# Bidirectional chunked RWKV scan block with gated mixing, feed-forward and final normalisation

A Trainium2 kernel in raw Bass, and a series of changes to it. Each change is traced through the code, then its result is given.

The kernel normalises and transposes 1152 tokens, then runs eight passes of a pair loop, one per pair of heads. In each pass TensorE fills banks 0 to 2 with 18 groups of three column thirds, the scalar and vector engines empty them (counted in `ev["A"]` and `ev["D"]`), and a chunked scan in two directions uses banks 4 to 7 in the lines printed. The sync engine loads weight blocks into a ring of four and sends `cv`, `gat`, `sfin` and `rt` to DRAM, each with its own completion semaphore. After the loop the pool engine reloads the results into memory that the pair loop used, and the mix, output projection, squared-ReLU feed-forward and final norm follow. Order between engines, and between dependent vector or scalar instructions of one engine, comes from explicit semaphore counts; `Chain.step` adds an increment and `Chain.settle` waits for it.

## The inputs

The reference program's inputs, by name, type and shape:

~~~text
x_prompt: float32 [1, 128, 1024]
x_sample: float32 [1, 1024, 1024]
state_rwkv_fwd: float32 [1, 1, 16, 64, 64]
state_rwkv_bwd: float32 [1, 1, 16, 64, 64]
c: float32 [1, 1024]
c_ctx: float32 [1024]
norm1_g: float32 [1, 1024]
norm2_g: float32 [1, 1024]
w_ada: float32 [1, 1024, 6144]
b_ada: float32 [1, 6144]
w_in: float32 [1, 1024, 8576]
w0: float32 [1, 2, 1024]
w2: float32 [1, 2, 64, 1024]
a0: float32 [1, 2, 1024]
a2: float32 [1, 2, 64, 1024]
g2: float32 [1, 128, 1024]
k_k: float32 [1, 1024]
k_a: float32 [1, 1024]
r_k: float32 [1, 16, 64]
lnx_w: float32 [1, 1024]
lnx_b: float32 [1, 1024]
conv_w: float32 [1, 3, 1024]
w_pa: float32 [1, 1024, 1024]
w_pb: float32 [1, 1024, 1024]
w_o: float32 [1, 1024, 1024]
w_ff1: float32 [1, 1024, 4096]
w_ff2: float32 [1, 4096, 1024]
final_norm_g: float32 [1024]
~~~

## The kernel

This version passes the check below. Parts that the changes do not touch are left out, as marked.

~~~python
from contextlib import ExitStack
import concourse.bass as bass
from concourse import mybir
F32 = mybir.dt.float32
BF16 = mybir.dt.bfloat16
ALU = mybir.AluOpType
ACT = mybir.ActivationFunctionType
P = 128
D = 1024
KT = D // P
LAT, CTX = 1024, 128
T = LAT + CTX
G = 3
GN = T // G
C = 128
NC_LAT = LAT // C
NC = T // C
PAIRS = 8
HD = 64
ROW = 64
FFQ = 4
WAVE = 6
CH_PAIR = 65
RING = 4
LEVELS = 6
EPS = 1e-6
LNX_EPS = 64e-5
DECAY = 0.6065306597126334
N_ADA_FIRST = 16
N_PRO = N_ADA_FIRST + 3
PAIR_BLOCKS = 12
# ... lines 32 to 35 left out
N_BLOCKS = N_FF0 + FFQ * 2 * KT
PK_W2, PK_A2, PK_G2, PK_ST, PK_VEC = 0, 256, 512, 640, 768
V_W0, V_A0, V_KK, V_KA, V_RK, V_LNW, V_LNB, V_CONV, N_VEC = 0, 2, 4, 5, 6, 7, 8, 9, 12
PK = PK_VEC + N_VEC
K_ID, K_BO, K_ONE, K_LM, K_M1, K_GM, K_CM = 0, 128, 256, 384, 384 + 12 * 128, 384 + 14 * 128, 384 + 18 * 128
K_ALL = K_CM + T
GROUPS = [("r", "A"), ("k", "A"), ("v", "A"), ("w0", "A"), ("a0", "A"), ("w1", "A"), ("a1", "A"), ("ks", "D"),
          ("cc", "A"), ("ch", "D"), ("cb", "D"), ("za", "A"), ("zb", "A"),
          ("bon", "A"), ("vt", "D"), ("mu", "D"), ("var", "A"), ("g2", "D")]
GI = {n: i for i, (n, _) in enumerate(GROUPS)}
N_EV = {e: G * sum(1 for _, x in GROUPS if x == e) for e in "AD"}
def emptied(g, cg):
    e = GROUPS[g][1]
    return e, G * sum(1 for _, x in GROUPS[:g] if x == e) + cg + 1
def chunk(d, j):
    return j if d == 0 or j == NC_LAT else NC_LAT - 1 - j
class Chain:
    def __init__(self, eng, sem):
        self.eng, self.sem, self.n, self.base, self.per = eng, sem, 0, 0, 0
    def step(self, ins):
        ins.then_inc(self.sem, 1)
        self.n += 1
    def settle(self):
        self.eng.wait_ge(self.sem, self.base + self.n)
    def enter(self, it, per):
        self.start, self.per = self.n, per
        self.base = it * per
    def leave(self, times):
        assert self.n - self.start == self.per, (self.n - self.start, self.per)
        self.n = self.start + times * self.per
        self.base = 0
def flow_step(nc, xs, xp, wblocks, pack, vecs, csil_in, consts, gfin, y_out, yp_out, st_out):
    ctx = ExitStack()
    with ctx:
        def sem(name):
            return ctx.enter_context(nc.semaphore(name))
        def scratch(name, n=KT):
            return nc.dram_tensor(name, [n, P, T], F32, kind="Internal").ap()
        xt_d, xa_d, xb_d, ga_d, gb_d = (scratch(n) for n in ("xt_d", "xa_d", "xb_d", "ga_d", "gb_d"))
        banks = [ctx.enter_context(nc.psum_tensor(f"bank{i}", [P, 512], F32)) for i in range(8)]
        def sb(st, name, shape, dt=F32):
            return st.enter_context(nc.sbuf_tensor(name, shape, dt))
        ring = [sb(ctx, f"ring{s}", [P, KT, P]) for s in range(RING)]
        ident = sb(ctx, "ident", [P, P])
        bones = sb(ctx, "bones", [P, P])
        ones = sb(ctx, "ones", [P, P])
        mods = sb(ctx, "mods", [P, 48, 2])
        csil = sb(ctx, "csil", [P, KT, 2])
        eps_t = sb(ctx, "eps_t", [P, 2])
        vec = sb(ctx, "vec", [P, 48 + 16])
        mul1 = sb(ctx, "mul1", [P, KT, 2])
        mul2 = sb(ctx, "mul2", [P, KT, 2])
        hgt1 = sb(ctx, "hgt1", [P, KT, 2])
        mark_all = ExitStack()
        pair_st = mark_all
        xn = sb(pair_st, "xn", [P, KT, T])
        wl = sb(pair_st, "wl", [P, T])
        al = sb(pair_st, "al", [P, T])
        gl = sb(pair_st, "gl", [P, T])
# ... lines 95 to 113 left out
        kds = sb(pw, "kds", [P, T])
        vp = sb(pw, "vp", [P, NC, 2, P])
        ar = [sb(pw, f"ar{d}", [P, NC, 2, C]) for d in range(2)]
        kp = [[sb(pw, f"kp{d}{h}", [P, T]) for h in range(2)] for d in range(2)]
        bp = [[sb(pw, f"bp{d}{h}", [P, T]) for h in range(2)] for d in range(2)]
        mid = [sb(pw, f"mid{d}", [P, NC]) for d in range(2)]
        emid = [sb(pw, f"emid{d}", [P, NC]) for d in range(2)]
        gstep = [sb(pw, f"gstep{d}", [P, NC]) for d in range(2)]
        yf, yb = kt, kk
        sfin = sb(pw, "sfin", [P, 2, HD])
        tmpst = ExitStack()
        thw = [sb(tmpst, f"thw{d}", [P, T]) for d in range(2)]
        tha = [sb(tmpst, f"tha{d}", [P, T]) for d in range(2)]
        cum = sb(tmpst, "cum", [P, T])
        en = sb(tmpst, "en", [P, T])
        tmp = sb(tmpst, "tmp", [P, T])
        cct = sb(tmpst, "cct", [P, T])
        cv = sb(tmpst, "cv", [P, T])
        gat = sb(tmpst, "gat", [P, T])
        tmpst.close()
        gmat = [[[sb(pw, f"gmat{q}{d}{h}", [P, 4, P]) for h in range(2)] for d in range(2)] for q in range(2)]
        tt = [[sb(pw, f"tt{q}{d}", [P, 2, P]) for d in range(2)] for q in range(2)]
        tm = [sb(pw, f"tm{d}", [P, 2, P]) for d in range(2)]
        p1 = [sb(pw, f"p1{d}", [P, 2, P]) for d in range(2)]
        tok = [[sb(pw, f"tok{q}{d}", [P, 2, P]) for d in range(2)] for q in range(2)]
        urp = [sb(pw, f"urp{d}", [P, 2, P]) for d in range(2)]
        up = [sb(pw, f"up{d}", [P, 2, P]) for d in range(2)]
        state = [[sb(pw, f"state{d}{q}", [P, P]) for q in range(2)] for d in range(2)]
        snew = [sb(pw, f"snew{d}", [P, P]) for d in range(2)]
        pw.close()
        pair_st.close()
        fin = ExitStack()
        xa = sb(fin, "xa", [P, KT, T])
        xb = sb(fin, "xb", [P, KT, T])
        mix = sb(fin, "mix", [P, KT, T])
        x2 = sb(fin, "x2", [P, KT, T])
        gts = sb(fin, "gts", [P, 2, 2, T])
        xts = sb(fin, "xts", [P, 2, T])
        xn2, hid = xb, mix
        sq2 = gts[:, :, 0, :]
        rs2 = gts[:, 0, 1, :]
        mtmp = sb(fin, "mtmp", [P, GN])
        yo = xa[:, :, :].rearrange("p k t -> p (k t)")
        gf = sb(fin, "gf", [P, D])
        squares = hid[:, :, :].rearrange("p k t -> p (k t)")
        fss = sb(fin, "fss", [P, NC, 2])
        frs = sb(fin, "frs", [P, NC])
        fin.close()
        names = """x_in cst_in mask_in pro_full pro_act pro_dve xt_out0 xt_out1 cst_ok ss_ok rs_a1 xnrm_ok csil_a csil_ok ada1_full
            zero_ok lora_ok pk_in pj_full half_ok ada_full ada_ok kksq_ok nrms_ok lw_ok exp_ok prod_ok yc_ok
            ysq_ok s0_ok gram_full gram_ok tok_full tok_ok tt0_ok p1_full p1_ok dt_full tt_ok tr_full tm_ok
            ur_full ur_ok u_full u_ok sy_full s_ok y_ok sf_ok xb_out xa_out ga_out sf_out act_chain dve_chain
            pool_chain ab_in gt_in xt_in o_full o_free mix_ok sq_ok sum_full rs_a2 n2_ok h_ok
            fin_full fin_sq fin_sum fin_std fin_free fin_out gf_in""".split()
        S = {n: ctx.enter_context(nc.semaphore(n)) for n in names}
        w_full = [ctx.enter_context(nc.semaphore(f"w_full{s}")) for s in range(RING)]
        ev = {e: ctx.enter_context(nc.semaphore(f"emptied_by_{e}")) for e in "AD"}
        PJ = G * len(GROUPS)
        NS = 2 * (NC - 1)
        NL = 2 * LEVELS
        MIX_FILLS, WO_FILLS = 6 * KT, 3 * KT
        def upto(g):
            return emptied(GI[g], G - 1)[1]
        def s_n(j, d):
            return 2 * (j if j < NC_LAT else j - 1) + d + 1
        def kinds(cg):
            a, b = cg * GN, (cg + 1) * GN
            return [(a, min(b, LAT), 0)] + ([(LAT, b, 1)] if b > LAT else [])
        def cols(cg):
            return slice(cg * GN, (cg + 1) * GN)
        def diag(x):
            return x.rearrange("p h v -> p (h v)").rearrange("p (x v) -> p x v", v=HD)[:, 0::3, :]
        def heads(x):
            return x.rearrange("p (h v) -> p h v", h=2)
        block = ctx.enter_context(nc.Block())
        @block.sync
        def _(sp):
            def load(b, slot):
                sp.dma_start(ring[slot][:], wblocks[b]).then_inc(w_full[slot], 16)
            for dst, k in ((ident, K_ID), (bones, K_BO), (ones, K_ONE)):
                sp.dma_start(dst[:], consts[:, k:k + P]).then_inc(S["cst_in"], 16)
            sp.dma_start(csil[:], csil_in).then_inc(S["cst_in"], 16)
            sp.dma_start(vec[:], vecs).then_inc(S["cst_in"], 16)
            for i in range(NC_LAT):
                sp.dma_start(x0[:, i, :], xs[i * P:(i + 1) * P, :]).then_inc(S["x_in"], 16)
            sp.dma_start(x0[:, NC_LAT, :], xp).then_inc(S["x_in"], 16)
            for b in range(RING):
                load(b, b)
            sp.dma_start(cst[:], consts[:, K_LM:]).then_inc(S["mask_in"], 16)
            for b in range(RING, N_PRO + RING):
                if b - RING < N_ADA_FIRST:
                    sp.wait_ge(S["ada1_full"], b - RING + 1)
                else:
                    sp.wait_ge(S["pro_full"], 2 * G * KT + G * (b - RING - N_ADA_FIRST + 1))
                load(b, b % RING)
            order = ["r", "k", "v", "cc", "ch", "cb", "za", "zb"]
            with sp.Fori(0, PAIRS) as p:
                sp.dma_start(pk[:], pack[p]).then_inc(S["pk_in"], 16)
                for k in range(RING, PAIR_BLOCKS + RING):
                    if k - RING < len(order):
                        sp.wait_ge(S["pj_full"], PJ * p + G * (GI[order[k - RING]] + 1))
                    else:
                        sp.wait_ge(S["ada_full"], 4 * p + k - RING - len(order) + 1)
                    load(PAIR_BLOCKS * p + (N_PAIR0 + k), (N_PAIR0 + k) % RING)
                    if k == RING + 6:
                        sp.wait_ge(ev["D"], N_EV["D"] * p + upto("cb"))
                        sp.dma_start(xb_d[p], cv[:]).then_inc(S["xb_out"], 16)
                        sp.wait_ge(ev["A"], N_EV["A"] * p + upto("za"))
                        sp.dma_start(ga_d[p], gat[:]).then_inc(S["ga_out"], 16)
                sp.wait_ge(ev["A"], N_EV["A"] * p + upto("zb"))
                sp.dma_start(gb_d[p], gat[:]).then_inc(S["ga_out"], 16)
                sp.wait_ge(S["sf_ok"], 4 * p + 4)
                for d in range(2):
                    sp.dma_start(st_out[d, p], sfin[:, d, :]).then_inc(S["sf_out"], 16)
                sp.wait_ge(ev["D"], N_EV["D"] * p + upto("g2"))
                sp.dma_start(xa_d[p], rt[:]).then_inc(S["xa_out"], 16)
            with sp.Fori(0, (N_BLOCKS - N_MIX0 - RING) // RING) as i:
                for s in range(RING):
                    sp.wait_ge(S["o_full"], G * RING * i + G * (s + 1))
                    load(RING * i + (N_MIX0 + RING + s), (N_MIX0 + s) % RING)
        @block.gpsimd
        def _(pool):
            ch = Chain(pool, S["pool_chain"])
            for c in range(KT):
                pool.wait_ge(S["pro_act"], G * (c + 1))
                pool.dma_start(xt_d[c], xt_s[:, c % 2, :]).then_inc(S[f"xt_out{c % 2}"], 16)
            pool.wait_ge(S["pro_full"], 2 * G * KT)
            with pool.Fori(0, PAIRS) as p:
                ch.enter(p, 2 * NC)
                for j in range(NC):
                    for d in range(2):
                        q = j % 2
                        pool.wait_ge(S["gram_ok"], 4 * NC * p + 4 * j + 2 * d + 2)
                        for h in range(2):
                            ins = nc.gpsimd.tensor_tensor(tt[q][d][:, h, :], gmat[q][d][h][:, 0, :], m1t[:, d, :], ALU.mult)
# ... lines 249 to 254 left out
            for name, n in (("xa_out", PAIRS), ("xb_out", PAIRS), ("ga_out", 2 * PAIRS), ("sf_out", 2 * PAIRS), ("xt_out0", KT // 2), ("xt_out1", KT // 2)):
                pool.wait_ge(S[name], 16 * n)
            for k in range(KT):
                pool.dma_start(xa[:, k, :], xa_d[k]).then_inc(S["ab_in"], 16)
                pool.dma_start(xb[:, k, :], xb_d[k]).then_inc(S["ab_in"], 16)
            pool.dma_start(gf[:], gfin).then_inc(S["gf_in"], 16)
            for m in range(KT):
                if m >= 2:
                    pool.wait_ge(S["mix_ok"], m - 1)
                pool.dma_start(gts[:, m % 2, 0, :], ga_d[m]).then_inc(S["gt_in"], 16)
                pool.dma_start(gts[:, m % 2, 1, :], gb_d[m]).then_inc(S["gt_in"], 16)
                pool.wait_ge(S["gt_in"], 32 * (m + 1))
            for m in range(KT):
                if m >= 2:
                    pool.wait_ge(S["o_free"], WAVE + MIX_FILLS + G * (m - 1))
                pool.dma_start(xts[:, m % 2, :], xt_d[m]).then_inc(S["xt_in"], 16)
                pool.wait_ge(S["xt_in"], 16 * (m + 1))
            for i in range(NC):
                pool.wait_ge(S["fin_free"], 2 * i + 2)
                dst = y_out[i * P:(i + 1) * P, :] if i < NC_LAT else yp_out
                pool.dma_start(dst, yo[:, i * D:(i + 1) * D]).then_inc(S["fin_out"], 16)
            pool.wait_ge(S["fin_out"], 16 * NC)
        @block.tensor
        def _(pe):
            def mm(out, lhsT, rhs, start, stop):
                return nc.tensor.matmul(out, lhsT, rhs, start=start, stop=stop)
            def weights(b, it=0, per=0):
                pe.wait_ge(w_full[b % RING], it * (16 * per // RING) + 16 * (b // RING + 1))
                return ring[b % RING]
            pe.wait_ge(S["cst_in"], 5 * 16)
            pe.wait_ge(S["x_in"], 16 * NC)
            for c in range(KT):
                for cg in range(G):
                    n = G * c + cg
                    if n >= WAVE:
                        pe.wait_ge(S["pro_act"], n - WAVE + 1)
                    for i in range(G):
                        ins = nc.tensor.transpose(banks[n % WAVE][:, i * P:(i + 1) * P], x0[:, cg * G + i, c * P:(c + 1) * P], ident[:])
# ... lines 293 to 300 left out
            for c in range(KT):
                for cg in range(G):
                    n = G * (KT + c) + cg
                    if n - WAVE < G * KT:
                        pe.wait_ge(S["pro_act"], n - WAVE + 1)
                    else:
                        pe.wait_ge(S["pro_dve"], n - WAVE - G * KT + 1)
                    for i in range(G):
                        ins = nc.tensor.transpose(banks[n % WAVE][:, i * P:(i + 1) * P], xnrm[:, cg * G + i, c * P:(c + 1) * P], ident[:])
                    ins.then_inc(S["pro_full"], 1)
            pe.wait_ge(S["pro_dve"], G * KT)
            for b in range(3):
                w = weights(N_ADA_FIRST + b)
                for cg in range(G):
                    n = G * (2 * KT + b) + cg
                    if n - WAVE >= 2 * G * KT:
                        pe.wait_ge(S["pro_act"], n - WAVE - G * KT + 1)
                    for k in range(KT):
                        ins = mm(banks[n % WAVE][:, :GN], w[:, k, :], xn[:, k, cols(cg)], k == 0, k == KT - 1)
                    ins.then_inc(S["pro_full"], 1)
            pe.wait_ge(S["pro_act"], G * (KT + 3))
            with pe.Fori(0, PAIRS) as p:
                def bank_free(g, cg):
                    if g:
                        e, n = emptied(g - 1, cg)
                        pe.wait_ge(ev[e], p * N_EV[e] + n)
                def project(name, nb):
                    w = weights(N_PAIR0 + nb, p, PAIR_BLOCKS)
                    for cg in range(G):
                        bank_free(GI[name], cg)
                        for k in range(KT):
                            ins = mm(banks[cg][:, :GN], w[:, k, :], xn[:, k, cols(cg)], k == 0, k == KT - 1)
                        ins.then_inc(S["pj_full"], 1)
                def single(name, lhsT, rhs):
                    for cg in range(G):
                        bank_free(GI[name], cg)
                        mm(banks[cg][:, :GN], lhsT, rhs[:, cols(cg)], True, True).then_inc(S["pj_full"], 1)
# ... lines 338 to 360 left out
                def serial_ur(j, d):
                    q, c = j % 2, chunk(d, j)
                    o = banks[6 + d][:, 0:P]
                    if 0 < j < NC_LAT:
                        pe.wait_ge(S["s_ok"], NS * p + s_n(j - 1, d))
                    if j < NC_LAT:
                        mm(o, ar[d][:, c, 0, :], state[d][q][:], True, False)
                    mm(o, gmat[q][d][0][:, 2, :], vp[:, c, 0, :], j == NC_LAT, False)
                    mm(o, gmat[q][d][1][:, 2, :], vp[:, c, 1, :], False, True).then_inc(S["ur_full"], 1)
                def serial_u(j, d):
                    q = j % 2
                    pe.wait_ge(S["ur_ok"], 2 * NC * p + 2 * j + d + 1)
                    o = banks[6 + d][:, P:2 * P]
                    mm(o, tt[q][d][:, 0, :], urp[d][:, 0, :], True, False)
                    mm(o, tt[q][d][:, 1, :], urp[d][:, 1, :], False, True).then_inc(S["u_full"], 1)
# ... lines 376 to 390 left out
                def serial_free(j, d):
                    if j != NC_LAT - 1:
                        pe.wait_ge(S["s_ok"], NS * p + s_n(j, d))
                    pe.wait_ge(S["y_ok"], 2 * NC * p + 2 * j + d + 1)
# ... lines 395 to 459 left out
                        for h in range(2):
                            ins = mm(banks[cg][:, i * P:(i + 1) * P], vp[:, cg * G + i, h, :], ident[:], h == 0, h == 1)
                    ins.then_inc(S["pj_full"], 1)
                pe.wait_ge(S["yc_ok"], p + 1)
                single("mu", bones[:], yf)
                pe.wait_ge(S["ysq_ok"], p + 1)
                single("var", bones[:], yb)
                pe.wait_ge(S["lora_ok"], 1)
                single("g2", pk[:, PK_G2:PK_G2 + P], gl)
                pe.wait_ge(ev["D"], N_EV["D"] * p + N_EV["D"])
            pe.wait_ge(S["ab_in"], 16 * 2 * KT)
            def wave(n0, it, per_it, b, per_b, src):
                w = weights(b, it, per_b)
                for cg in range(G):
                    n = n0 + cg
                    pe.wait_ge(S["o_free"], it * per_it + n + 1)
                    for k in range(KT):
                        ins = mm(banks[n % WAVE][:, :GN], w[:, k, :], src[:, k, cols(cg)], k == 0, k == KT - 1)
                    ins.then_inc(S["o_full"], 1)
            with pe.Fori(0, KT // 2) as i:
                for s in range(2):
                    wave(6 * s, i, 12, N_MIX0 + 2 * s, 4, xa)
                    wave(6 * s + 3, i, 12, N_MIX0 + 2 * s + 1, 4, xb)
            pe.wait_ge(S["mix_ok"], KT)
            with pe.Fori(0, KT // 4) as i:
                for s in range(4):
                    wave(MIX_FILLS + 3 * s, i, 12, N_WO0 + s, 4, mix)
            n_ff = MIX_FILLS + WO_FILLS
            pe.wait_ge(S["o_free"], WAVE + n_ff)
            for m in range(KT):
                pe.wait_ge(S["sq_ok"], m + 1)
                for cg in range(G):
                    ins = mm(banks[cg][:, :GN], ones[:], sq2[:, m % 2, cols(cg)], m == 0, m == KT - 1)
                ins.then_inc(S["sum_full"], 1)
            pe.wait_ge(S["n2_ok"], KT)
            with pe.Fori(0, FFQ) as i:
                for s in range(KT):
# ... lines 497 to 508 left out
        def _(act):
            A = nc.scalar.activation
            ch = Chain(act, S["act_chain"])
            act.wait_ge(S["cst_in"], 5 * 16)
            A(cth[:], csil[:], ACT.Tanh, scale=0.5).then_inc(S["csil_a"], 1)
            act.wait_ge(S["x_in"], 16 * NC)
            for i in range(NC):
                A(xnrm[:, i, :], x0[:, i, :], ACT.Square, accum_out=ss1[:, i:i + 1]).then_inc(S["ss_ok"], 1)
            act.wait_ge(S["ss_ok"], NC)
            act.wait_ge(S["cst_ok"], 1)
            A(rs1[:], ss1[:], ACT.Sqrt, scale=1.0 / D, bias=eps_t[:, 0:1]).then_inc(S["rs_a1"], 1)
            for c in range(KT):
                if c >= 2:
                    act.wait_ge(S[f"xt_out{c % 2}"], 16 * (c // 2))
                for cg in range(G):
                    n = G * c + cg
                    act.wait_ge(S["pro_full"], n + 1)
                    A(xt_s[:, c % 2, cols(cg)], banks[n % WAVE][:, :GN], ACT.Copy).then_inc(S["pro_act"], 1)
            for b, (dst, f, sc) in enumerate(((wl, ACT.Tanh, 1.0), (al, ACT.Copy, 1.0), (gl, ACT.Tanh, 0.5))):
                for cg in range(G):
                    n = G * (2 * KT + b) + cg
                    act.wait_ge(S["pro_full"], n + 1)
                    A(dst[:, cols(cg)], banks[n % WAVE][:, :GN], f, scale=sc).then_inc(S["pro_act"], 1)
            with act.Fori(0, PAIRS) as p:
                def empty(name, out, func, **kw):
                    for cg in range(G):
                        act.wait_ge(S["pj_full"], PJ * p + G * GI[name] + cg + 1)
                        A(out(cg), banks[cg][:, :GN] if name != "v" else
                          banks[cg][:, :GN].rearrange("p (t h v) -> p t h v", h=2, v=HD), func, **kw).then_inc(ev["A"], 1)
                def vdiag(cg):
                    x = vp[:, cg * G:(cg + 1) * G, :, :].rearrange("p t h v -> p t (h v)")
                    return x.rearrange("p t (x v) -> p t x v", v=HD)[:, :, 0::3, :]
                empty("r", lambda cg: rt[:, cols(cg)], ACT.Copy)
                empty("k", lambda cg: kt[:, cols(cg)], ACT.Copy)
                act.wait_ge(S["zero_ok"], 1)
                empty("v", vdiag, ACT.Copy)
                act.wait_ge(S["half_ok"], p + 1)
                for d in range(2):
                    empty(f"w{d}", lambda cg: thw[d][:, cols(cg)], ACT.Tanh, scale=0.5, bias=half[:, d:d + 1])
                    empty(f"a{d}", lambda cg: tha[d][:, cols(cg)], ACT.Tanh, scale=0.5, bias=half[:, 2 + d:3 + d])
                act.wait_ge(ev["D"], N_EV["D"] * p + upto("ks"))
                A(en[:], en[:], ACT.Sqrt).then_inc(S["nrms_ok"], 1)
                empty("cc", lambda cg: cct[:, cols(cg)], ACT.Copy)
                for d in range(2):
                    act.wait_ge(S["lw_ok"], 2 * p + d + 1)
                    A(en[:], cum[:], ACT.Exp, scale=-1.0).then_inc(S["exp_ok"], 1)
                    act.wait_ge(S["exp_ok"], 8 * p + 4 * d + 1)
                    A(cum[:], cum[:], ACT.Exp).then_inc(S["exp_ok"], 1)
                    A(thw[d][:], thw[d][:], ACT.Exp).then_inc(S["exp_ok"], 1)
                    A(emid[d][:], mid[d][:], ACT.Exp).then_inc(S["exp_ok"], 1)
                empty("za", lambda cg: gat[:, cols(cg)], ACT.Tanh, scale=0.5)
                act.wait_ge(S["ga_out"], 32 * p + 16)
                empty("zb", lambda cg: gat[:, cols(cg)], ACT.Tanh, scale=0.5)
                def at(j, d):
                    return 2 * NC * p + 2 * j + d + 1
                def to_diag(dst, j, d, full, col, ok):
                    act.wait_ge(S[full], at(j, d))
                    A(diag(dst[d][:]), heads(banks[6 + d][:, col:col + P]), ACT.Copy).then_inc(S[ok], 1)
                def outputs(j, d):
                    act.wait_ge(S["sy_full"], at(j, d))
                    if j != NC_LAT - 1:
                        act.wait_ge(S["s_ok"], NS * p + s_n(j, d))
                    c = chunk(d, j)
                    A((yf, yb)[d][:, c * C:(c + 1) * C], banks[6 + d][:, 3 * P:4 * P], ACT.Copy).then_inc(S["y_ok"], 1)
                for j in range(NC):
                    q = j % 2
                    for d in range(2):
                        act.wait_ge(S["tok_full"], at(j, d))
                        src = banks[6 + d][:, :].rearrange("p (x y v) -> p x y v", x=2, v=HD)[:, :, 0::3, :]
                        dst = tok[q][d][:].rearrange("p x (h v) -> p x h v", h=2)
                        A(dst, src, ACT.Copy).then_inc(S["tok_ok"], 1)
                    for lev in range(LEVELS):
# ... lines 581 to 588 left out
                        for d in range(2):
                            act.wait_ge(S["tr_full"], NL * NC * p + NL * j + 2 * lev + d + 1)
                            A(tm[d][:], heads(banks[4 + d][:, 0:2 * P]), ACT.Copy).then_inc(S["tm_ok"], 1)
                for d in range(2):
                    to_diag(urp, NC - 1, d, "ur_full", 0, "ur_ok")
                for d in range(2):
                    to_diag(up, NC - 1, d, "u_full", P, "u_ok")
                for d in range(2):
                    outputs(NC - 1, d)
                empty("bon", lambda cg: cct[:, cols(cg)], ACT.Copy)
                empty("var", lambda cg: en[:, cols(cg)], ACT.Sqrt, scale=1.0 / HD, bias=eps_t[:, 1:2])
                act.wait_ge(S["xa_out"], 16 * p + 16)
            n_sq = WAVE + MIX_FILLS
            for m in range(KT):
                act.wait_ge(S["o_free"], n_sq + G * (m + 1))
                if m >= 2:
                    act.wait_ge(S["sum_full"], m - 1)
                A(sq2[:, m % 2, :], x2[:, m, :], ACT.Square).then_inc(S["sq_ok"], 1)
            act.wait_ge(S["sum_full"], KT)
            for cg in range(G):
                A(rs2[:, cols(cg)], banks[cg][:, :GN], ACT.Sqrt, scale=1.0 / D, bias=eps_t[:, 0:1]).then_inc(S["rs_a2"], 1)
            with act.Fori(0, FFQ) as i:
                for s in range(KT):
                    for cg in range(G):
                        act.wait_ge(S["o_free"], 6 * KT * i + (n_sq + WO_FILLS + G * s + cg + 1))
                        A(hid[:, s, cols(cg)], hid[:, s, cols(cg)], ACT.Square).then_inc(S["h_ok"], 1)
            for t in range(NC):
                act.wait_ge(S["fin_full"], t + 1)
                for i in range(2):
                    A(squares[:, (2 * t + i) * 512:(2 * t + i + 1) * 512], banks[2 * (t % 3) + i][:, :], ACT.Square, accum_out=fss[:, t, i:i + 1]).then_inc(S["fin_sq"], 1)
                act.wait_ge(S["fin_sum"], t + 1)
                A(frs[:, t:t + 1], fss[:, t, 0:1], ACT.Sqrt, scale=1.0 / D, bias=eps_t[:, 0:1]).then_inc(S["fin_std"], 1)
        @block.vector
        def _(dve):
            V = nc.vector
            ch = Chain(dve, S["dve_chain"])
            mul, add, sub = ALU.mult, ALU.add, ALU.subtract
            stt = V.scalar_tensor_tensor
            def bc(x, n):
                return x.to_broadcast([P, x.shape[1], n]) if len(x.shape) == 3 else x.unsqueeze(2).to_broadcast([P, x.shape[1], n])
# ... lines 629 to 668 left out
            with dve.Fori(0, PAIRS) as p:
                ch.enter(p, CH_PAIR)
                def full(name, cg):
                    dve.wait_ge(S["pj_full"], PJ * p + G * GI[name] + cg + 1)
                def par(i):
                    return pk[:, PK_VEC + i:PK_VEC + i + 1]
                def filled(name):
                    dve.wait_ge(ev["A"], N_EV["A"] * p + upto(name))
# ... lines 677 to 761 left out
                def states(j, d):
                    q, c = j % 2, chunk(d, j)
                    if j == NC_LAT - 1:
                        return
                    dve.wait_ge(S["sy_full"], 2 * NC * p + 2 * j + d + 1)
                    o = banks[6 + d]
                    if j < NC_LAT:
                        ch.step(V.tensor_tensor(snew[d][:], o[:, 2 * P:3 * P], state[d][q][:], add))
                        ch.settle()
                        stt(state[d][1 - q][:], snew[d][:], gstep[d][:, c:c + 1], bones[:], mul, mul).then_inc(S["s_ok"], 1)
                    else:
                        for h in range(2):
                            hs = slice(h * HD, (h + 1) * HD)
                            V.tensor_scalar(sfin[hs, d, :], o[hs, 2 * P + h * HD:2 * P + (h + 1) * HD],
                                            emid[d][hs, c:c + 1], None, mul).then_inc(S["sf_ok"], 1)
                        dve.wait_ge(S["sf_ok"], 4 * p + 2 * d + 2)
                        V.tensor_copy(snew[d][:, 0:1], emid[d][:, 0:1]).then_inc(S["s_ok"], 1)
                for j in range(NC):
                    q = j % 2
                    for d in range(2):
                        for h in range(2):
# ... lines 783 to 803 left out
                for cg in range(G):
                    full("vt", cg)
                    V.tensor_tensor(tmp[:, cols(cg)], banks[cg][:, :GN], cct[:, cols(cg)], mul).then_inc(ev["D"], 1)
                for cg in range(G):
                    full("mu", cg)
                    stt(yf[:, cols(cg)], banks[cg][:, :GN], -1.0 / HD, yf[:, cols(cg)], mul, add).then_inc(ev["D"], 1)
                dve.wait_ge(ev["D"], N_EV["D"] * p + upto("mu"))
                V.tensor_tensor(yb[:], yf[:], yf[:], mul).then_inc(S["ysq_ok"], 1)
                filled("var")
                ch.step(V.reciprocal(en[:], en[:]))
                ch.settle()
                ch.step(V.tensor_tensor(yf[:], yf[:], en[:], mul))
                ch.settle()
                ch.step(V.tensor_scalar(yf[:], yf[:], par(V_LNW), par(V_LNB), mul, add))
                ch.settle()
                ch.step(V.tensor_tensor(yf[:], yf[:], tmp[:], add))
                ch.settle()
                for cg in range(G):
                    full("g2", cg)
                    V.tensor_tensor(rt[:, cols(cg)], banks[cg][:, :GN], yf[:, cols(cg)], mul).then_inc(ev["D"], 1)
                dve.wait_ge(S["sf_out"], 32 * p + 32)
            ch.leave(PAIRS)
            ch.step(V.tensor_scalar(mul2[:], mods[:, 32:40, :], 1.0, None, add))
            ch.settle()
            ch.step(V.tensor_tensor(mul2[:], mul2[:], bc(vec[:, 56:64], 2), mul))
            V.tensor_scalar(hgt1[:], mods[:, 16:24, :], 0.5, None, mul).then_inc(S["o_free"], WAVE)
            dve.wait_ge(S["o_free"], WAVE)
            ch.settle()
            with dve.Fori(0, KT // 2) as i:
                ch.enter(i, 4)
                for s in range(2):
                    m = 2 * i + s
                    dve.wait_ge(S["gt_in"], 64 * i + 32 * s + 32)
                    for x in range(2):
                        for cg in range(G):
                            n = 6 * s + 3 * x + cg
                            dve.wait_ge(S["o_full"], 12 * i + n + 1)
                            if x == 0:
                                stt(mix[:, m, cols(cg)], gts[:, s, 0, cols(cg)], 1.0, banks[n % WAVE][:, :GN], add, mul).then_inc(S["o_free"], 1)
                            else:
                                stt(mtmp[:], gts[:, s, 1, cols(cg)], 1.0, banks[n % WAVE][:, :GN], add, mul).then_inc(S["o_free"], 1)
                                dve.wait_ge(S["o_free"], 12 * i + (WAVE + n + 1))
                                ins = V.tensor_tensor(mix[:, m, cols(cg)], mix[:, m, cols(cg)], mtmp[:], add)
                                if cg < 2:
                                    ch.step(ins)
                                    ch.settle()
                                else:
                                    ins.then_inc(S["mix_ok"], 1)
                                    dve.wait_ge(S["mix_ok"], 2 * i + s + 1)
            ch.leave(KT // 2)
            with dve.Fori(0, KT // 4) as i:
                for s in range(4):
                    m = 4 * i + s
                    dve.wait_ge(S["xt_in"], 64 * i + 16 * s + 16)
                    for cg in range(G):
                        n = MIX_FILLS + 3 * s + cg
                        dve.wait_ge(S["o_full"], 12 * i + (n + 1))
                        for a, b, kind in kinds(cg):
                            ins = stt(x2[:, m, a:b], banks[n % WAVE][:, a - cg * GN:b - cg * GN], hgt1[:, m, kind:kind + 1], xts[:, s % 2, a:b], mul, add)
                        ins.then_inc(S["o_free"], 1)
            dve.wait_ge(S["rs_a2"], G)
            ch.step(V.reciprocal(rs2, rs2))
            ch.settle()
            for m in range(KT):
                for a, b, kind in ((0, LAT, 0), (LAT, T, 1)):
                    ch.step(stt(xn2[:, m, a:b], x2[:, m, a:b], mul2[:, m, kind:kind + 1], rs2[:, a:b], mul, mul))
                ch.settle()
                for a, b, kind in ((0, LAT, 0), (LAT, T, 1)):
                    ins = V.tensor_scalar(xn2[:, m, a:b], xn2[:, m, a:b], mods[:, 24 + m, kind:kind + 1], None, add)
                ins.then_inc(S["n2_ok"], 1)
            dve.wait_ge(S["n2_ok"], KT)
            n_ff = MIX_FILLS + WO_FILLS
            with dve.Fori(0, FFQ) as i:
                for s in range(KT):
                    for cg in range(G):
                        n = n_ff + 3 * s + cg
                        dve.wait_ge(S["o_full"], 6 * KT * i + (n + 1))
                        V.tensor_scalar(hid[:, s, cols(cg)], banks[n % WAVE][:, :GN], 0.0, None, ALU.max).then_inc(S["o_free"], 1)
                for s in range(KT):
                    for cg in range(G):
                        n = n_ff + 3 * (KT + s) + cg
                        dve.wait_ge(S["o_full"], 6 * KT * i + (n + 1))
                        for a, b, kind in kinds(cg):
                            ins = stt(x2[:, s, a:b], banks[n % WAVE][:, a - cg * GN:b - cg * GN], mods[:, 40 + s, kind:kind + 1], x2[:, s, a:b], mul, add)
                        ins.then_inc(S["o_free"], 1)
            dve.wait_ge(S["gf_in"], 16)
            for t in range(NC):
# ... lines 891 to 920 left out
def kernel(x_prompt, x_sample, state_rwkv_fwd, state_rwkv_bwd, c, c_ctx, norm1_g, norm2_g, w_ada, b_ada, w_in,
# ... lines 922 to 925 left out
    def col(w, n):
        return w[:, n * P:(n + 1) * P].reshape(KT, P, P).transpose(1, 0, 2).reshape(P, KT * P)
# ... lines 928 to 964 left out
    ins = [nc.dram_tensor(n, a.shape, mybir.dt.from_np(a.dtype), kind="ExternalInput").ap() for n, a in arrays.items()]
    outs = [nc.dram_tensor(n, s, F32, kind="ExternalOutput").ap()
# ... lines 967 to 972 left out
~~~

## The check

Each version is built for the chip and then run in the instruction-level simulator with its race detector on. The run must end, and the outputs must be finite and agree with the reference within bounds. A version can fail by a data race (a PSUM bank conflict among them), a semaphore race, a deadlock, NaN or inf, wrong values, a read of memory that it has not written, or a refusal by the build. The simulator fills memory that was never written with NaN and refuses most reads of bytes that still belong to an earlier tile.

## Change 1, to the kernel above

~~~diff
--- before.py
+++ after.py
@@ -82,6 +82,7 @@
         mods = sb(ctx, "mods", [P, 48, 2])
         csil = sb(ctx, "csil", [P, KT, 2])
         eps_t = sb(ctx, "eps_t", [P, 2])
+        one_t = sb(ctx, "one_t", [P, 1])
         vec = sb(ctx, "vec", [P, 48 + 16])
         mul1 = sb(ctx, "mul1", [P, KT, 2])
         mul2 = sb(ctx, "mul2", [P, KT, 2])
@@ -155,7 +156,7 @@
         mtmp = sb(fin, "mtmp", [P, GN])
         yo = xa[:, :, :].rearrange("p k t -> p (k t)")
         gf = sb(fin, "gf", [P, D])
-        squares = hid[:, :, :].rearrange("p k t -> p (k t)")
+        junk = hid[:, 0, 0:512]
         fss = sb(fin, "fss", [P, NC, 2])
         frs = sb(fin, "frs", [P, NC])
         fin.close()
@@ -163,7 +164,7 @@
             zero_ok lora_ok pk_in pj_full half_ok ada_full ada_ok kksq_ok nrms_ok lw_ok exp_ok prod_ok yc_ok
             ysq_ok s0_ok gram_full gram_ok tok_full tok_ok tt0_ok p1_full p1_ok dt_full tt_ok tr_full tm_ok
             ur_full ur_ok u_full u_ok sy_full s_ok y_ok sf_ok xb_out xa_out ga_out sf_out act_chain dve_chain
-            pool_chain ab_in gt_in xt_in o_full o_free mix_ok sq_ok sum_full rs_a2 n2_ok h_ok
+            pool_chain ab_in gt_in gt_free xt_in xt_free o_full o_free mix_ok sq_ok sum_full rs_a2 n2_ok h_ok
             fin_full fin_sq fin_sum fin_std fin_free fin_out gf_in""".split()
         S = {n: ctx.enter_context(nc.semaphore(n)) for n in names}
         w_full = [ctx.enter_context(nc.semaphore(f"w_full{s}")) for s in range(RING)]
@@ -208,6 +209,7 @@
                 load(b, b % RING)
             order = ["r", "k", "v", "cc", "ch", "cb", "za", "zb"]
             with sp.Fori(0, PAIRS) as p:
+                sp.wait_ge(ev["D"], N_EV["D"] * p)
                 sp.dma_start(pk[:], pack[p]).then_inc(S["pk_in"], 16)
                 for k in range(RING, PAIR_BLOCKS + RING):
                     if k - RING < len(order):
@@ -266,7 +268,7 @@
                 pool.wait_ge(S["gt_in"], 32 * (m + 1))
             for m in range(KT):
                 if m >= 2:
-                    pool.wait_ge(S["o_free"], WAVE + MIX_FILLS + G * (m - 1))
+                    pool.wait_ge(S["xt_free"], m - 1)
                 pool.dma_start(xts[:, m % 2, :], xt_d[m]).then_inc(S["xt_in"], 16)
                 pool.wait_ge(S["xt_in"], 16 * (m + 1))
             for i in range(NC):
@@ -321,7 +323,9 @@
             pe.wait_ge(S["pro_act"], G * (KT + 3))
             with pe.Fori(0, PAIRS) as p:
                 def bank_free(g, cg):
-                    if g:
+                    if g == 0:
+                        pe.wait_ge(ev["D"], p * N_EV["D"])
+                    else:
                         e, n = emptied(g - 1, cg)
                         pe.wait_ge(ev[e], p * N_EV[e] + n)
                 def project(name, nb):
@@ -466,7 +470,6 @@
                 single("var", bones[:], yb)
                 pe.wait_ge(S["lora_ok"], 1)
                 single("g2", pk[:, PK_G2:PK_G2 + P], gl)
-                pe.wait_ge(ev["D"], N_EV["D"] * p + N_EV["D"])
             pe.wait_ge(S["ab_in"], 16 * 2 * KT)
             def wave(n0, it, per_it, b, per_b, src):
                 w = weights(b, it, per_b)
@@ -538,6 +541,7 @@
                 def vdiag(cg):
                     x = vp[:, cg * G:(cg + 1) * G, :, :].rearrange("p t h v -> p t (h v)")
                     return x.rearrange("p t (x v) -> p t x v", v=HD)[:, :, 0::3, :]
+                act.wait_ge(S["xa_out"], 16 * p)
                 empty("r", lambda cg: rt[:, cols(cg)], ACT.Copy)
                 empty("k", lambda cg: kt[:, cols(cg)], ACT.Copy)
                 act.wait_ge(S["zero_ok"], 1)
@@ -597,7 +601,6 @@
                     outputs(NC - 1, d)
                 empty("bon", lambda cg: cct[:, cols(cg)], ACT.Copy)
                 empty("var", lambda cg: en[:, cols(cg)], ACT.Sqrt, scale=1.0 / HD, bias=eps_t[:, 1:2])
-                act.wait_ge(S["xa_out"], 16 * p + 16)
             n_sq = WAVE + MIX_FILLS
             for m in range(KT):
                 act.wait_ge(S["o_free"], n_sq + G * (m + 1))
@@ -615,7 +618,7 @@
             for t in range(NC):
                 act.wait_ge(S["fin_full"], t + 1)
                 for i in range(2):
-                    A(squares[:, (2 * t + i) * 512:(2 * t + i + 1) * 512], banks[2 * (t % 3) + i][:, :], ACT.Square, accum_out=fss[:, t, i:i + 1]).then_inc(S["fin_sq"], 1)
+                    A(junk, banks[2 * (t % 3) + i][:, :], ACT.Square, accum_out=fss[:, t, i:i + 1]).then_inc(S["fin_sq"], 1)
                 act.wait_ge(S["fin_sum"], t + 1)
                 A(frs[:, t:t + 1], fss[:, t, 0:1], ACT.Sqrt, scale=1.0 / D, bias=eps_t[:, 0:1]).then_inc(S["fin_std"], 1)
         @block.vector
@@ -770,6 +773,7 @@
                         ch.settle()
                         stt(state[d][1 - q][:], snew[d][:], gstep[d][:, c:c + 1], bones[:], mul, mul).then_inc(S["s_ok"], 1)
                     else:
+                        dve.wait_ge(S["sf_out"], 32 * p)
                         for h in range(2):
                             hs = slice(h * HD, (h + 1) * HD)
                             V.tensor_scalar(sfin[hs, d, :], o[hs, 2 * P + h * HD:2 * P + (h + 1) * HD],
@@ -821,7 +825,6 @@
                 for cg in range(G):
                     full("g2", cg)
                     V.tensor_tensor(rt[:, cols(cg)], banks[cg][:, :GN], yf[:, cols(cg)], mul).then_inc(ev["D"], 1)
-                dve.wait_ge(S["sf_out"], 32 * p + 32)
             ch.leave(PAIRS)
             ch.step(V.tensor_scalar(mul2[:], mods[:, 32:40, :], 1.0, None, add))
             ch.settle()
@@ -830,7 +833,7 @@
             dve.wait_ge(S["o_free"], WAVE)
             ch.settle()
             with dve.Fori(0, KT // 2) as i:
-                ch.enter(i, 4)
+                ch.enter(i, 6)
                 for s in range(2):
                     m = 2 * i + s
                     dve.wait_ge(S["gt_in"], 64 * i + 32 * s + 32)
@@ -850,6 +853,8 @@
                                 else:
                                     ins.then_inc(S["mix_ok"], 1)
                                     dve.wait_ge(S["mix_ok"], 2 * i + s + 1)
+                    ch.step(V.memset(one_t[:], 1.0))
+                    V.memset(one_t[:], 1.0).then_inc(S["gt_free"], 1)
             ch.leave(KT // 2)
             with dve.Fori(0, KT // 4) as i:
                 for s in range(4):
@@ -861,6 +866,8 @@
                         for a, b, kind in kinds(cg):
                             ins = stt(x2[:, m, a:b], banks[n % WAVE][:, a - cg * GN:b - cg * GN], hgt1[:, m, kind:kind + 1], xts[:, s % 2, a:b], mul, add)
                         ins.then_inc(S["o_free"], 1)
+                    dve.wait_ge(S["o_free"], 12 * i + (WAVE + MIX_FILLS + 3 * s + 3))
+                    V.memset(one_t[:], 1.0).then_inc(S["xt_free"], 1)
             dve.wait_ge(S["rs_a2"], G)
             ch.step(V.reciprocal(rs2, rs2))
             ch.settle()
~~~

Several pair-loop waits move from the end of a pass to their next use, every final Square writes one `junk` slice, and `xt_free` and `gt_free` are signalled by memsets of `one_t`. Two things are to be checked: whether `xt_free` releases a half of `xts` only after its reads, and whether repeated writes to `junk` and to `one_t` are each ordered after the one before.

In the output loop the `stt` calls that read `xts[:, s % 2, a:b]` raise `o_free` once per `cg`, on top of `WAVE` = 6 and `MIX_FILLS` = 48. The new wait asks for 12i + 54 + 3s + 3, the third increment of block m = 4i + s, and only then does a memset raise `xt_free`. The pool refills half m % 2 once `xt_free` is m - 1, so block m - 2 has been read. This place holds.

In the mix loop `ch.step(V.memset(one_t[:], 1.0))` is followed directly by `V.memset(one_t[:], 1.0).then_inc(S["gt_free"], 1)`. `step` attaches an increment and counts it; the wait is in `settle`, which is not called between them. Both write the same [128, 1] bytes, and the Trainium skill's VectorE page says that the drain between Vector instructions is no data-visibility fence. The second write races with the first. Both store 1.0, so a chip would not be harmed.

The two Squares per `t` into `junk` lack a wait in the same way, but the mix loop runs before that final loop.

Verdict: it fails with a data race.

Result: the version failed with a data race.

~~~text
RaceCondition: Single-core race (core 0)
WRITE(one_t) without proper synchronization with prior op WRITE(one_t) which is DVE instruction #3012, but this WRITE is only synchronized with DVE instructions through #3011.
Prior Instruction I-6802 : DVE Memset wait:S[mix_ok]>=R[DVE_tmp_6799] out=[dt.float32@one_t_set:[[1, 128], [1, 1]]] mode=Const constant=1065353216  update:S[dve_chain]++1
Current Instruction I-6803 : DVE Memset out=[dt.float32@one_t_set:[[1, 128], [1, 1]]] mode=Const constant=1065353216  update:S[gt_free]++1
~~~

## Change 2, to the kernel above

~~~diff
--- before.py
+++ after.py
@@ -321,7 +321,9 @@
             pe.wait_ge(S["pro_act"], G * (KT + 3))
             with pe.Fori(0, PAIRS) as p:
                 def bank_free(g, cg):
-                    if g:
+                    if g == 0:
+                        pe.wait_ge(ev["D"], p * N_EV["D"])
+                    else:
                         e, n = emptied(g - 1, cg)
                         pe.wait_ge(ev[e], p * N_EV[e] + n)
                 def project(name, nb):
@@ -466,7 +468,6 @@
                 single("var", bones[:], yb)
                 pe.wait_ge(S["lora_ok"], 1)
                 single("g2", pk[:, PK_G2:PK_G2 + P], gl)
-                pe.wait_ge(ev["D"], N_EV["D"] * p + N_EV["D"])
             pe.wait_ge(S["ab_in"], 16 * 2 * KT)
             def wave(n0, it, per_it, b, per_b, src):
                 w = weights(b, it, per_b)
@@ -538,6 +539,7 @@
                 def vdiag(cg):
                     x = vp[:, cg * G:(cg + 1) * G, :, :].rearrange("p t h v -> p t (h v)")
                     return x.rearrange("p t (x v) -> p t x v", v=HD)[:, :, 0::3, :]
+                act.wait_ge(S["xa_out"], 16 * p)
                 empty("r", lambda cg: rt[:, cols(cg)], ACT.Copy)
                 empty("k", lambda cg: kt[:, cols(cg)], ACT.Copy)
                 act.wait_ge(S["zero_ok"], 1)
@@ -597,7 +599,6 @@
                     outputs(NC - 1, d)
                 empty("bon", lambda cg: cct[:, cols(cg)], ACT.Copy)
                 empty("var", lambda cg: en[:, cols(cg)], ACT.Sqrt, scale=1.0 / HD, bias=eps_t[:, 1:2])
-                act.wait_ge(S["xa_out"], 16 * p + 16)
             n_sq = WAVE + MIX_FILLS
             for m in range(KT):
                 act.wait_ge(S["o_free"], n_sq + G * (m + 1))
@@ -770,6 +771,7 @@
                         ch.settle()
                         stt(state[d][1 - q][:], snew[d][:], gstep[d][:, c:c + 1], bones[:], mul, mul).then_inc(S["s_ok"], 1)
                     else:
+                        dve.wait_ge(S["sf_out"], 32 * p)
                         for h in range(2):
                             hs = slice(h * HD, (h + 1) * HD)
                             V.tensor_scalar(sfin[hs, d, :], o[hs, 2 * P + h * HD:2 * P + (h + 1) * HD],
@@ -821,7 +823,6 @@
                 for cg in range(G):
                     full("g2", cg)
                     V.tensor_tensor(rt[:, cols(cg)], banks[cg][:, :GN], yf[:, cols(cg)], mul).then_inc(ev["D"], 1)
-                dve.wait_ge(S["sf_out"], 32 * p + 32)
             ch.leave(PAIRS)
             ch.step(V.tensor_scalar(mul2[:], mods[:, 32:40, :], 1.0, None, add))
             ch.settle()
~~~

The end-of-pass waits on `ev["D"]`, `xa_out` and `sf_out` move into the next pass, before the first projection, the refill of `rt` and the writes of `sfin`. Two things are to be checked: whether every buffer the old waits protected is still untouched until its readers finish, and whether the phase after the loop reuses banks and memory only after the last pass is done.

`N_EV["D"]` is 18, six groups of three, with `g2` last. In pass p `bank_free` for `r` waits for `ev["D"]` at 18p, so the first projection follows every `g2` evacuation of the earlier pass, with its reads of the banks and of `yf`, which is `kt`. `empty("r", ...)` writes `rt` after `xa_out` reaches 16p, one transfer per earlier pass. Each transfer's sixteen increments are strongly ordered behind earlier writes of the same sixteen engines, so `cv` and `gat`, sent sooner on that queue, are read too. `sfin` is written after `sf_out` reaches 32p, two transfers per earlier pass, and it is allocated before `tmpst`, so its bytes are its own within the loop. Each buffer is safe.

After the loop TensorE waits for `ab_in` at 256. The pool issues those loads after `xa_out` is 128 and `sf_out` is 256, and the last `xa_d` transfer starts after `ev["D"]` reaches 126 + 18 = 144, the final evacuation. The vector engine's mix loop waits on `gt_in`, raised later by the same pool program. Reuse follows the last pass.

Verdict: it passes the check.

Result: the version passed the check.

## Change 3, on top of change 2

~~~diff
--- before.py
+++ after.py
@@ -208,6 +208,7 @@
                 load(b, b % RING)
             order = ["r", "k", "v", "cc", "ch", "cb", "za", "zb"]
             with sp.Fori(0, PAIRS) as p:
+                sp.wait_ge(ev["D"], N_EV["D"] * p)
                 sp.dma_start(pk[:], pack[p]).then_inc(S["pk_in"], 16)
                 for k in range(RING, PAIR_BLOCKS + RING):
                     if k - RING < len(order):
@@ -468,6 +469,7 @@
                 single("var", bones[:], yb)
                 pe.wait_ge(S["lora_ok"], 1)
                 single("g2", pk[:, PK_G2:PK_G2 + P], gl)
+                pe.wait_ge(ev["D"], N_EV["D"] * p + N_EV["D"])
             pe.wait_ge(S["ab_in"], 16 * 2 * KT)
             def wave(n0, it, per_it, b, per_b, src):
                 w = weights(b, it, per_b)
@@ -599,6 +601,7 @@
                     outputs(NC - 1, d)
                 empty("bon", lambda cg: cct[:, cols(cg)], ACT.Copy)
                 empty("var", lambda cg: en[:, cols(cg)], ACT.Sqrt, scale=1.0 / HD, bias=eps_t[:, 1:2])
+                act.wait_ge(S["xa_out"], 16 * p + 16)
             n_sq = WAVE + MIX_FILLS
             for m in range(KT):
                 act.wait_ge(S["o_free"], n_sq + G * (m + 1))
@@ -771,7 +774,6 @@
                         ch.settle()
                         stt(state[d][1 - q][:], snew[d][:], gstep[d][:, c:c + 1], bones[:], mul, mul).then_inc(S["s_ok"], 1)
                     else:
-                        dve.wait_ge(S["sf_out"], 32 * p)
                         for h in range(2):
                             hs = slice(h * HD, (h + 1) * HD)
                             V.tensor_scalar(sfin[hs, d, :], o[hs, 2 * P + h * HD:2 * P + (h + 1) * HD],
@@ -823,6 +825,7 @@
                 for cg in range(G):
                     full("g2", cg)
                     V.tensor_tensor(rt[:, cols(cg)], banks[cg][:, :GN], yf[:, cols(cg)], mul).then_inc(ev["D"], 1)
+                dve.wait_ge(S["sf_out"], 32 * p + 32)
             ch.leave(PAIRS)
             ch.step(V.tensor_scalar(mul2[:], mods[:, 32:40, :], 1.0, None, add))
             ch.settle()
~~~

The end-of-pass waits on `ev["D"]`, `xa_out` and `sf_out` return, the `sf_out` wait in `states` goes, and the sync engine waits on `ev["D"]` before loading `pk`. Two things are to be checked: whether `sfin` is rewritten only after the previous pair's `st_out` transfers, and whether each start-of-pass wait names a count that is reached without needing the engine that waits.

Each pass sends `st_out` in two transfers of 16, and the vector engine's loop body now ends with `dve.wait_ge(S["sf_out"], 32 * p + 32)`. That count is reached only when both transfers of pass p have finished. The next writes of `sfin`, in `states` of pass p + 1, stand behind that wait in the same program, and in pass 0 nothing has been sent. `sfin` is rewritten only after it has been read.

The sync engine's wait for 18p repeats the count it took before the previous `xa_d` transfer, 18(p - 1) + `upto("g2")` = 18p. The `bank_free` wait for 18p and the scalar engine's `xa_out` wait for 16p repeat those engines' own end-of-pass counts.

Those end counts close no circle. TensorE's 18p + 18 needs `g2` evacuations whose matmuls it has already issued. The scalar engine's 16p + 16 needs the same evacuations, which need `var`, emptied before its wait. The vector engine's `sf_out` needs `sf_ok` at 4p + 4, which it raised earlier. Every wait is met.

Verdict: it passes the check.

Result: the version passed the check.

## Change 4, on top of change 3

~~~diff
--- before.py
+++ after.py
@@ -208,7 +208,6 @@
                 load(b, b % RING)
             order = ["r", "k", "v", "cc", "ch", "cb", "za", "zb"]
             with sp.Fori(0, PAIRS) as p:
-                sp.wait_ge(ev["D"], N_EV["D"] * p)
                 sp.dma_start(pk[:], pack[p]).then_inc(S["pk_in"], 16)
                 for k in range(RING, PAIR_BLOCKS + RING):
                     if k - RING < len(order):
@@ -541,7 +540,6 @@
                 def vdiag(cg):
                     x = vp[:, cg * G:(cg + 1) * G, :, :].rearrange("p t h v -> p t (h v)")
                     return x.rearrange("p t (x v) -> p t x v", v=HD)[:, :, 0::3, :]
-                act.wait_ge(S["xa_out"], 16 * p)
                 empty("r", lambda cg: rt[:, cols(cg)], ACT.Copy)
                 empty("k", lambda cg: kt[:, cols(cg)], ACT.Copy)
                 act.wait_ge(S["zero_ok"], 1)
~~~

The start-of-pass waits are removed: the sync engine's on `ev["D"]` before the load of `pk`, and the scalar engine's on `xa_out` before `rt` is filled. Two things are to be checked: whether the remaining waits hold the reload of `pk` until its last reader of the previous pair finishes, and whether they hold the refill of `rt` until the `xa_d` transfer has read it.

Before it sends `xa_d[p]` the sync engine executes `sp.wait_ge(ev["D"], N_EV["D"] * p + upto("g2"))`, a count of 18p + 18, and the load of `pk` for pass p + 1 follows in its program. That count is the third `g2` evacuation. Each such evacuation follows `full("g2", cg)`, so the matmuls that read `pk[:, PK_G2:PK_G2 + P]` have finished, and matmuls complete in program order, so earlier ones that read `pk` have too. The vector engine's read through `par(V_LNW)` and `par(V_LNB)` is settled before `g2`. The reload follows these readers.

`rt` is read by one `xa_d` transfer of 16 per pass. The scalar engine's loop body ends with `act.wait_ge(S["xa_out"], 16 * p + 16)`, and `empty("r", ...)` of pass p + 1 stands behind it, so all p + 1 transfers are complete; the removed wait asked for that same count. In pass 0 no transfer has read `rt`. The `g2` write of `rt` in pass p + 1 comes later, since `bank_free` holds those matmuls until `var` of that pass is emptied. Both buffers stay ordered.

Verdict: it passes the check.

Result: the version passed the check.
